# A change to a kernel

A Trainium2 kernel in raw Bass. Each change is traced through the code before it is run; then its result is given, and at the end why.

## The inputs

From the reference program:

~~~python
D_MODEL = 1024
BATCH = 1
SEQ = 512
DEPTH = 2
GRID_W = 64
Q_BLOCK = 128
ROPE_THETA = 10000.0
EPS = 1e-6
GQA_HEADS = 8
GQA_KV_HEADS = 2
GQA_GROUP = GQA_HEADS // GQA_KV_HEADS
GQA_HEAD_DIM = 64
GQA_WIDTH = GQA_HEADS * GQA_HEAD_DIM
GQA_KV_WIDTH = GQA_KV_HEADS * GQA_HEAD_DIM
MLA_HEADS = 8
MLA_Q_RANK = 256
MLA_KV_RANK = 128
MLA_NOPE_DIM = 64
MLA_ROPE_DIM = 32
MLA_V_DIM = 64
MLA_QK_DIM = MLA_NOPE_DIM + MLA_ROPE_DIM
MLA_WIDTH = MLA_HEADS * MLA_V_DIM
MIX_WIDTH = GQA_WIDTH + MLA_WIDTH
IN_SIZES = (GQA_WIDTH, GQA_KV_WIDTH, GQA_KV_WIDTH, MLA_Q_RANK, MLA_KV_RANK + MLA_ROPE_DIM)
IN_WIDTH = sum(IN_SIZES)
IN_OFFSETS = tuple(int(v) for v in np.cumsum(IN_SIZES)[:-1])
MEM_TOKENS = 256
MEM_HEADS = 4
MEM_HEAD_DIM = 128
MEM_WIDTH = MEM_HEADS * MEM_HEAD_DIM
N_EXPERTS = 16
EXPERT_FF = 512
EC_CAPACITY_FACTOR = 2
CTX_LEN = 256
N_GROUPS = 4
GROUP_W = D_MODEL // N_GROUPS
HEAD_DIM = 64
N_HEADS = GROUP_W // HEAD_DIM
NA_WIN_ROWS = 8
NA_WIN_COLS = 16
def setup_inputs(seed=0):
    out = dict(first_inputs(seed))
    for name, value in second_inputs(seed + 1).items():
        if name != "x":
            out[name + "_2"] = value
    return out
def setup_inputs(seed=0):
    import zlib
    import numpy as np
    out = dict(_drawn_inputs(seed))
    spreads = {}
    factors = {'gqa_q_norm': 3.982,
     'gqa_k_norm': 3.686,
     'mla_q_norm': 3.524,
     'out_norm_gqa': 2.927,
     'out_norm_mla': 3.155,
     'ln_mem': 8.0,
     'ln_mem_kv': 8.0,
     'ln_ffn': 3.695,
     'ln_final': 2.809,
     'norm1_g_2': 7.996,
     'norm2_g_2': 4.569,
     'na_rpb_2': 41.251,
     'sgu_ln_g_2': 8.0,
     'sgu_ln_b_2': 8.0,
     'sgu_b_2': 8.0,
     'diff_lq1_2': 8.0,
     'diff_lk1_2': 8.0,
     'diff_lq2_2': 8.0,
     'diff_lk2_2': 8.0,
     'diff_subln_g_2': 64.0,
     'final_g_2': 9.061}
    for name, (base, spread) in spreads.items():
        noise = np.random.default_rng([zlib.crc32(name.encode()), seed]).standard_normal(out[name].shape)
        drawn = base * np.exp(spread * noise) if base else spread * noise
        out[name] = __import__('jax').numpy.asarray(drawn.astype(out[name].dtype))
    for name, factor in factors.items():
        out[name] = (out[name] * factor).astype(out[name].dtype)
    return out
~~~

## The kernel

This version passes the check below. Parts that the changes do not touch are left out, as marked.

~~~python
import math
from contextlib import ExitStack
import numpy as np
import concourse.bass as bass
from concourse import mybir
from concourse.alu_op_type import AluOpType as ALU
F32 = mybir.dt.float32
F32R = mybir.dt.float32r
ACT = mybir.ActivationFunctionType
AX = mybir.AxisListType.X
ADD, MUL, SUB, MAX = ALU.add, ALU.mult, ALU.subtract, ALU.max
P = 128
D = 1024
KD = D // P
T = 512
TB = T // P
CT = 256
L = 2
EPS = 1e-6
# ... lines 20 to 22 left out
EXPERTS, CAP, FF = 16, 64, 512
PAIRS = EXPERTS // 2
# ... lines 25 to 33 left out
V1 = {}
_at = 0
for _l in range(L):
    for _n, _w in (("ln_mix", 8), ("gqa_q", 1), ("gqa_k", 1), ("mla_q", 2), ("mla_kv", 1), ("out_g", 4), ("out_m", 4),
                   ("ln_mem", 8), ("ln_mkv", 8), ("ln_ffn", 8)):
        V1[_n, _l] = _at
        _at += _w
# ... lines 41 to 47 stand in the diff
V2["cond"] = _at
_at += 16
V2["final"] = _at
# ... lines 51 to 102 left out
    feat = np.zeros((P, 2, P))
# ... lines 104 to 143 left out
BLOCKS = {}
# ... lines 145 to 151 left out
    lead, (rows, cols) = a.shape[:-2], a.shape[-2:]
# ... lines 153 to 162 left out
        self.known, self.sems, self.at = known, sems, {}
    def put(self, key, value):
        assert key not in self.at, key
        self.at[key] = value
    def after(self, key):
        sem, value = self.known[key] if self.known is not None else ("tensor_step", 1)
        return self.sems[sem], value
class Done:
    def __init__(self, steps, name):
        self.steps, self.name, self.count = steps, name, 0
    def __call__(self, *keys):
        self.count += 1
        for key in keys:
            self.steps.put(key, (self.name, self.count))
        return self.steps.sems[self.name], 1
    def meet(self, name):
        self.steps.put(("meet", name, self.name), (self.name, self.count))
        if self.steps.known is None:
            return []
        others = [self.steps.known["meet", name, o] for o in ENGINES if o != self.name]
        return [(self.steps.sems[o], value) for o, value in others if value > 0]
class Ring:
    def __init__(self, steps, name, slots):
        self.steps, self.name, self.slots, self.n, self.owner, self.former = steps, name, slots, 0, {}, None
    def take(self, key):
        slot = self.n % len(self.slots)
        self.n += 1
        self.former = self.free(self.owner[slot]) if slot in self.owner else None
        self.owner[slot] = key
        self.steps.put(("slot", self.name, key), slot)
        return self.slots[slot]
# ... lines 194 to 201 left out
    def get(self, key):
        known = self.steps.known
        return self.slots[0 if known is None else known[("slot", self.name, key)]]
# ... lines 205 to 207 left out
    def free(self, key):
        return ("free", self.name, key)
def build(nc, A, known):
    ctx = ExitStack()
    with ctx:
        def sem(name):
            return ctx.enter_context(nc.semaphore(name))
        tensor_step, vector_step, scalar_step, pool_step = (sem(n) for n in ENGINES)
        sems = dict(zip(ENGINES, (tensor_step, vector_step, scalar_step, pool_step)))
        st = Steps(known, sems)
        after = st.after
# ... lines 219 to 226 left out
        def sb(name, n, dtype=F32, stack=ctx):
            return stack.enter_context(nc.sbuf_tensor(name, [P, n], dtype))
# ... lines 229 to 234 stand in the diff
            arena = sb("arena", ARENA, stack=shared)
        weight_parts_of = [sb(f"weight_part_{i}", CHUNK, F32R) for i in range(NW)]
        def rounded(name, at, n):
# ... lines 238 to 248 left out
        def v1(name, l=None, k=0, rows=P):
            c = V1[name if l is None else (name, l)] + k
            return vec1[0:rows, c:c + 1]
# ... lines 252 to 271 left out
        PB = Ring(st, "PB", banks[0:6])
        PB.pairs = [p[:, :] for p in pairs[0:3]]
        PO = Ring(st, "PO", banks[6:8])
        W = Ring(st, "W", [w[:, :] for w in weights])
# ... lines 276 to 292 left out
        for l in range(L):
# ... lines 294 to 307 left out
            for e in range(PAIRS):
# ... lines 309 to 312 left out
                for ch in range(2):
# ... lines 314 to 328 stand in the diff
            chunk(("cos_n", l), fo[:, 0:TB * T], TB, T)
            chunk(("sin_n", l), fo[:, TB * T:2 * TB * T], TB, T)
            if l == 0:
                chunk(("dft_c", l), fo[:, 2 * TB * T:o], 4, CT)
# ... lines 333 to 338 stand in the diff
            cols("w_nv", 768)
            outs(2)
            cols("w_dv", 2048)
# ... lines 342 to 357 left out
        WF = lambda key: ("free", "W", key)
        HIGH_SLOTS = (5, 6, 7)
# ... lines 360 to 366 stand in the diff
            slot_of[key], former_of[key] = i, holder[i][1]
            holder[i] = (n, WF(key))
# ... lines 369 to 380 left out
        used = []
# ... lines 382 to 388 stand in the diff
        def turned(S, u):
            return S["PT"][u[4]] if isinstance(S["PT"], list) else S["PT"]
        B = {}
# ... lines 392 to 430 left out
        C = c(KD, CT)
        vec2 = c(N2)
        ADA = [c(48, 2) for _ in range(L)]
        G1 = [c(KD, 2) for _ in range(L)]
        G2 = [c(KD, 2) for _ in range(L)]
# ... lines 436 to 439 left out
        for l in range(L):
            c = Carve(base2)
            H = c(KD, T + CT)
# ... lines 443 to 469 left out
            c = Carve(base2 + 2 * KD * (T + CT))
# ... lines 471 to 477 stand in the diff
        def units(kind, l, pairs, blocks, heads=2):
# ... lines 479 to 513 left out
        def _(eng):
            done = Done(st, "tensor_step")
            meet = done.meet
            def weight(key):
                assert load_order[len(used)] == key, (load_order[len(used)], key)
                used.append(key)
                eng.wait_ge(*after(("w", key)))
                return as_dims(weights[slot_of[key]], dims_of[key])
# ... lines 522 to 563 left out
            def tile(key, lhs, rhs, n=T, rows=P, free=(), ring=PB, needs=()):
                o = ring.take(key)[0:rows, 0:n]
                if ring.former:
                    eng.wait_ge(*after(ring.former))
                for k, (a, b) in enumerate(zip(lhs, rhs)):
                    if needs:
                        eng.wait_ge(*after(needs[k]))
# ... lines 571 to 580 stand in the diff
                        eng.wait_ge(*after(ring.former))
                    mm(ring.get(("ms", tag))[:, 0:n], mat(ones), S["AC"].get(tag)[:, 0:n], True, False).then_inc(*done(S["AC"].free(tag)))
                    return
                eng.wait_ge(*after(("sq", tag, k)))
# ... lines 585 to 591 left out
            def norm_sums(tag, S, ks, nk, ones, n=T, ring=PO):
                for k in ks:
                    norm_sum(tag, S, k, nk, ones, n, ring)
# ... lines 595 to 662 left out
            for l in range(L):
# ... lines 664 to 730 left out
                        tile(("S", u), [S["QM"].get((l, h))[0:QK, q * P:q * P + P]], [S["KM"].get((l, h))[0:QK, :]],
                             free=(S["QM"].free((l, h)), S["KM"].free((l, h))) if q == TB - 1 else ())
# ... lines 733 to 785 left out
                    tile(("S", pu + (0,)), [S["QT"][:, j, q * P:q * P + P]], [S["KT"][:, j, :]], n=CT)
# ... lines 787 to 800 left out
                H = S["H"]
# ... lines 802 to 908 left out
                def scatter(p):
                    for ch in range(2):
                        eng.wait_ge(*after(("yc", l, p, ch)))
                    eng.wait_ge(*after(("otc", l, p)))
                    for k in range(KD):
# ... lines 914 to 921 stand in the diff
                    in_proj(p)
# ... lines 923 to 936 stand in the diff
                    if ring.former:
                        eng.wait_ge(*after(ring.former))
                    eng.wait_ge(*after(("cs",)))
                o = ring.get(("ada", l, q))
                w = weight(("ada", l, q, k))
                for g in range(4):
                    i = mm(o[32 * g:32 * g + 2, :], CS[:, k, :], w[:, 512 * g:512 * g + 512], k == 0, k == KD - 1)
                i.then_inc(*done(WF(("ada", l, q, k)), *((("out", ("ada", l, q)),) if k == KD - 1 else ())))
            def ada_turn(l, q, ring):
                eng.wait_ge(*after(("ad", l, q)))
                o = ring.take(("adT", l, q))
                if ring.former:
                    eng.wait_ge(*after(ring.former))
                for c in range(4):
                    i = tr(o[:, c * P:c * P + P], AD[:, c * P:c * P + P])
                i.then_inc(*done(("out", ("adT", l, q))))
            def norm_pairs(n, l, S, ks):
                for k in ks:
                    norm_sum((f"n{n}x", l), S, k, KD, "one1024")
                    if n == 1 or l == 0:
                        norm_sum((f"n{n}c", l), S, k, KD, "one1024", CT)
            for l in range(L):
                S = B["four", l]
# ... lines 960 to 977 stand in the diff
                        lhs = [w[:, k, P * j:P * j + P] for k in range(KD)]
                        first = key == "fa" and j == 0
                        tile((key, l, j), lhs, [H[:, k, 0:T] for k in range(KD)], needs=[("h2", ("n1x", l), k) for k in range(KD)] if first else (),
                             free=(WF((name, l)),) if j == 1 and not ctx_too and last else ())
                        if ctx_too:
                            tile((key, l, j, "c"), lhs, [H[:, k, T:T + CT] for k in range(KD)], n=CT, needs=[("h2", ("n1c", l), k) for k in range(KD)] if first else (),
                                 free=(WF((name, l)),) if j == 1 and last else ())
                    return w
# ... lines 986 to 990 left out
                def out_proj(g, ms=range(KD)):
                    Y = S["YG"]
# ... lines 993 to 997 left out
                    for m in ms:
                        lhs = [w[:, k, P * m:P * m + P] for k in range(2)]
                        end = (WF(("w_out", l, g)),) if m == KD - 1 else ()
                        tile(("o2", l, g, m), lhs, [Y[:, k, 0:T] for k in range(2)], free=() if both else end)
                        if both:
# ... lines 1003 to 1009 stand in the diff
                nb = 6 if both else 4
                for c in range(nb):
# ... lines 1012 to 1017 stand in the diff
                for j in range(2):
                    tile(("fy", l, j), [S["UV"][:, c, j, P * i:P * i + P] for i in range(2) for c in range(TB)],
                         [w[:, c, :] for w in (wc, ws) for c in range(TB)], free=(WF(("cos_n", l)), WF(("sin_n", l))) if j else ())
# ... lines 1021 to 1025 left out
                meet(("sgu", l))
                S = B["sgu", l]
# ... lines 1028 to 1033 stand in the diff
                for j in range(2):
                    for i0, cs in enumerate((range(TB), range(TB, nb))[:1 + both]):
# ... lines 1036 to 1038 left out
                        for c in cs:
                            for g in range(2):
# ... lines 1041 to 1046 stand in the diff
                        eng.wait_ge(*after(("h2", ("n1c", l), k)))
                S = B["na", l]
# ... lines 1049 to 1179 left out
        def _(eng):
# ... lines 1181 to 1183 left out
            eps = lambda rows=P: v1("eps", rows=rows)
# ... lines 1185 to 1187 left out
            def squares(tag, S, srcs, n=T, needs=None):
                for k, a in enumerate(srcs):
                    if needs:
                        eng.wait_ge(*after(needs(k)))
                    r, key = (S["AC"], tag) if k == 0 and summed_first(tag) else (S["SQ"], (tag, k))
                    s = r.take(key)
# ... lines 1194 to 1205 stand in the diff
            def copy(dst, key, src, *keys, ring=PB, **k):
                eng.wait_ge(*after(("out", key)))
                act(dst, src, **k).then_inc(*done(ring.free(key), *keys))
# ... lines 1209 to 1257 left out
            def round_tiles(dst, src, needs, keys):
                for k, (a, b) in enumerate(zip(dst, src)):
# ... lines 1260 to 1265 stand in the diff
            for l in range(L):
                S = B["mix", l]
# ... lines 1268 to 1368 left out
                H = S["H"]
# ... lines 1370 to 1402 left out
                for p in range(PAIRS):
# ... lines 1404 to 1425 left out
                    if l and p == 4:
                        eng.wait_ge(*after(("vec2",)))
                        act(CE.rearrange("p a b -> p (a b)"), v2("cond", n=16), ACT.Tanh, scale=0.5).then_inc(*done(("ce",)))
                        for i in range(L):
                            eng.wait_ge(*after(("lamd", i)))
                            act(LAM[i][:, 2:4], LAM[i][:, 0:2], ACT.Exp).then_inc(*done(("lame", i)))
# ... lines 1432 to 1449 stand in the diff
                            eng.wait_ge(*after(ring.former))
                        act(s[:, 0:(T, CT)[r]], (X, C)[r][:, k, :], ACT.Square).then_inc(*done(("sq",) + key))
            def mod_shift(n, l, H, both, parts=None):
                for r in range(2 if both else 1):
                    tag = (f"n{n}{'xc'[r]}", l)
                    cols = slice(0, T) if r == 0 else slice(T, T + CT)
                    for k in range(KD):
                        eng.wait_ge(*after(("h", tag, k)))
                        dst = H if parts is None else parts
                        act(dst[:, k, cols], H[:, k, cols], ACT.Identity, bias=ADA[l][:, (0 if n == 1 else 24) + k, r:r + 1]).then_inc(*done(("h2" if parts is None else "hh", tag, k)))
            def ada_rows(l, q, ring):
                eng.wait_ge(*after(("out", ("ada", l, q))))
                eng.wait_ge(*after(("ad0",)))
                if (l, q) != (0, 0):
                    eng.wait_ge(*after(("out", ("adT", l, q - 1) if q else ("adT", 0, 2))))
                for g in range(4):
                    act(AD[32 * g:32 * g + 2, :], ring.get(("ada", l, q))[32 * g:32 * g + 2, :]).then_inc(*done(*((("ad", l, q), ring.free(("ada", l, q))) if g == 3 else ())))
                    eng.wait_ge(scalar_step, done.count)
            for l in range(L):
# ... lines 1469 to 1490 stand in the diff
                Y = S["YG"]
# ... lines 1492 to 1516 left out
                keys = [k for j in range(2) for k in ([(("su", l, j), T)] + ([(("su", l, j, "c"), CT)] if both else []))]
# ... lines 1518 to 1526 left out
                act(yy, S["BN"][:, 0:nb, 7:8].rearrange("p a b -> p b a"), ACT.Ln, bias=eps()).then_inc(*done())
# ... lines 1528 to 1533 stand in the diff
                def high(dst, key, scale, j, i):
                    cols = (slice(0, T), slice(T, T + CT))[i]
                    eng.wait_ge(*after(("out", key)))
                    act(S[dst][:, j, cols], PB.get(key)[:, 0:(T, CT)[i]], scale=scale).then_inc(*done((key[0] + "h", l, j, i)))
# ... lines 1538 to 1684 left out
        def _(eng):
            done = Done(st, "vector_step")
            meet = done.meet
            stt = lambda o, a, s, b, p, q: eng.scalar_tensor_tensor(out=o, in0=a, scalar=s, in1=b, op0=p, op1=q)
            tt = eng.tensor_tensor
            ts = eng.tensor_scalar
            eng.wait_ge(*after(("vec1",)))
# ... lines 1692 to 1708 stand in the diff
                for k in range(len(src)):
                    keys = names(k) + ((S["Y"].free(tag),) if k == len(src) - 1 else ()) + (tuple(frees[k]) if frees else ())
                    stt(dst[k], src[k], gains(k), y, MUL, MUL).then_inc(*done(*keys))
# ... lines 1712 to 1717 left out
                    eng.tensor_reduce(s[:, 0:1], PB.get(("S", u))[:, 0:n], AX, MAX, negate=True).then_inc(*done(("nb", u)))
# ... lines 1719 to 1725 left out
                    eng.tensor_copy(pt[:, 0:blocks, :], PB.get_pair(("T", u))[:, 0:blocks * P].rearrange("p (c q) -> p c q", c=blocks)).then_inc(*done(PB.free(("T", u)), ("pt", u, 0)))
# ... lines 1727 to 1768 left out
            for l in range(L):
# ... lines 1770 to 1875 left out
                H = S["H"]
# ... lines 1877 to 1887 left out
                H = S["H"]
# ... lines 1889 to 1983 left out
                for p in range(PAIRS):
# ... lines 1985 to 2000 left out
                    if l and p == 6:
# ... lines 2002 to 2012 stand in the diff
                    tag = (f"n{n}{'xc'[r]}", l)
                    N = (T, CT)[r]
                    cols = slice(0, T) if r == 0 else slice(T, T + CT)
                    y = rstd(tag, S, PO, N)
                    for k in range(KD + 2):
                        if k < KD:
                            stt(H[:, k, cols], (X, C)[r][:, k, :], (G1, G2)[n - 1][l][:, k, r:r + 1], y, MUL, MUL).then_inc(*done(("h", tag, k), *((S["Y"].free(tag),) if k == KD - 1 else ())))
                        if parts and k >= 2:
                            eng.wait_ge(*after(("hh", tag, k - 2)))
                            stt(parts["HL"][:, k - 2, cols], H[:, k - 2, cols], ADA[l][:, 22 + k, r:r + 1], parts["HH"][:, k - 2, cols], ADD, SUB).then_inc(*done(("h2", tag, k - 2)))
            def ada_columns(l, q, ring):
                key = ("adT", l, q)
                eng.wait_ge(*after(("out", key)))
                src = ring.get(key).rearrange("p (c g r) -> p g c r", c=4, g=4)
# ... lines 2027 to 2048 stand in the diff
                    for m in ms:
                        key = ("o2", l, g, m)
                        eng.wait_ge(*after(("out", key)))
                        stt(X[:, m, :], PB.get(key), ADA[l][:, 16 + m, 0:1], X[:, m, :], MUL, ADD).then_inc(*done(PB.free(key), *((("x", ("o2", l), m),) if last else ())))
# ... lines 2053 to 2100 left out
                for j in range(2):
                    for i in range(1 + both):
                        key = ("sg", l, j, i)
                        n = (TB, 2)[i]
                        cols = (slice(0, T), slice(T, T + CT))[i]
                        eng.wait_ge(*after(("out", key)))
                        bias = v2("sgu_b", l, 128 * j, n=128).unsqueeze(1).broadcast_to([P, n, P])
                        tt(S["TM"][:, 0:n * P].rearrange("p (c q) -> p c q", c=n), PB.get(key)[:, 0:n * P].rearrange("p (c q) -> p c q", c=n), bias, ADD).then_inc(*done(PB.free(key)))
# ... lines 2109 to 2114 stand in the diff
                eng.memset(S["ZERO"], 0.0).then_inc(*done())
                def low(dst, high, key, scale, j, i):
                    cols = (slice(0, T), slice(T, T + CT))[i]
                    eng.wait_ge(*after((key[0] + "h", l, j, i)))
                    stt(S[dst][:, j, cols], PB.get(key)[:, 0:(T, CT)[i]], scale, S[high][:, j, cols], MUL, SUB).then_inc(*done(PB.free(key), (key[0] + "l", l, j, i)))
# ... lines 2120 to 2141 left out
                        eng.tensor_tensor_reduce(p[:, 0:T], PB.get(("S", u)), S["BM"].get(u), -1.0, 3.0e38, ADD, ALU.min,
                                                 s[:, 0:1]).then_inc(*done(PB.free(("S", u)), S["BM"].free(u)))
# ... lines 2144 to 2228 left out
                for n, (kind, s, i) in enumerate(order):
# ... lines 2230 to 2234 left out
                    if kind == "ff1":
                        for m in range(2 * i, 2 * i + 2):
                            N = T + CT if both else T
# ... lines 2238 to 2241 left out
                    for m in range(4 * i, 4 * i + 4):
                        key = ("f2", l, s, m)
                        eng.wait_ge(*after(("out", key)))
                        stt(X[:, m, :], PB.get(key), ADA[l][:, 40 + m, 0:1], X[:, m, :], MUL, ADD).then_inc(*done(PB.free(key), *((("x", ("ff", l), m),) if s == SLABS - 1 else ())))
                        if both:
                            key = ("f2c", l, s, m)
# ... lines 2248 to 2254 stand in the diff
        @block.gpsimd
        def _(eng):
# ... lines 2257 to 2260 left out
            def cosine(key, rkey, S, tab_c, rows=P, ring="QR"):
# ... lines 2262 to 2264 left out
                    eng.wait_ge(*after(S["TA"].former))
# ... lines 2266 to 2278 stand in the diff
                for other in meet(("mix", l)):
# ... lines 2280 to 2300 left out
                for c in range(TB):
                    for kh in range(2):
                        cols = slice(512 * kh, 512 * kh + 512)
                        eng.wait_ge(*after(("hnc", l, c, kh)))
                        eng.tensor_tensor(S["HNL"][:, c, cols], S["HN"][:, c, cols], S["HNH"][:, c, cols], SUB).then_inc(*done(("hnl", l, c, kh)))
# ... lines 2306 to 2319 stand in the diff
                    eng.wait_ge(*other)
# ... lines 2321 to 2359 left out
def small_vectors(v):
# ... lines 2361 to 2363 left out
    one = np.zeros((P, N1), f)
# ... lines 2365 to 2367 left out
    for l in range(L):
        for name, src in (("ln_mix", "ln_mix"), ("mla_q", "mla_q_norm"), ("mla_kv", "mla_kv_norm"), ("out_g", "out_norm_gqa"),
                          ("out_m", "out_norm_mla"), ("ln_mem", "ln_mem"), ("ln_mkv", "ln_mem_kv"), ("ln_ffn", "ln_ffn")):
# ... lines 2371 to 2373 left out
        put(two, V2["norm1", l], tiles(v["norm1_g_2"][l]))
        put(two, V2["norm2", l], tiles(v["norm2_g_2"][l]))
# ... lines 2376 to 2380 left out
        put(two, V2["lam", l], np.tile(np.concatenate([v[n][l] for n in ("diff_lq1_2", "diff_lk1_2", "diff_lq2_2", "diff_lk2_2")]), (P, 1)))
# ... lines 2382 to 2387 stand in the diff
WEIGHTS = ["w_in", "w_q_b", "w_kv_b", "w_o", "w_mem_q", "w_mem_kv", "w_mem_o", "w_router", "w_gate", "w_up", "w_down",
           "ada_w_2", "w_in_2", "w_out_2", "w_ff1_2", "w_ff2_2"]
def kernel(**inputs):
# ... lines 2391 to 2401 left out
    bias = v["na_rpb_2"][..., off]
# ... lines 2403 to 2406 left out
    def program(known):
        nc = bacc.Bacc("TRN2", target_bir_lowering=False, num_devices=1)
        A = {n[3:]: nc.dram_tensor(n, a.shape, F32, kind="ExternalInput").ap() for n, a in arrays.items()}
        A["out"] = nc.dram_tensor("out_x", (D, T), F32, kind="ExternalOutput").ap()
# ... lines 2411 to 2416 left out
~~~

## The check

Each version is built for the chip and then run in the instruction-level simulator with its race detector on. The run must end, and the outputs must be finite and agree with the reference within bounds. A version can fail by a data race, a semaphore race, a deadlock, NaN or inf, wrong values, a read of memory that it has not written, or a refusal by the build. The simulator fills memory that was never written with NaN and refuses most reads of bytes that still belong to an earlier tile.

## Change 1, to the kernel above

~~~diff
--- before.py
+++ after.py
@@ -41,7 +41,8 @@
 V1["ln_final"] = _at
 _at += 8
 V1["eps"] = _at
-_at += 1
+V1["eps_squared"] = _at + 1
+_at += 2
 N1 = _at
 V2 = {}
 _at = 0
@@ -229,6 +230,7 @@
         mats = sb("mats", len(MATS) * P)
         vec1 = sb("vec1", N1)
         ident_rounded = sb("ident_rounded", P, F32R)
+        final = sb("final_scales", 3 * KD)
         X = sb("x", KD * T)[:, :].rearrange("p (k t) -> p k t", k=KD)
         with ExitStack() as shared:
             weights = [sb(f"weight_{i}", CHUNK, stack=shared) for i in range(NW)]
@@ -314,15 +316,17 @@
                     for hf in range(2):
                         packed(("w_down", l, e, ch, hf), "w_down", (l, 2 * e + hf), ch, 4, 512)
         for l in range(L):
-            if l == 0:
-                for q in range(3):
+            def conditioned(q):
+                if l == 0:
                     for k in range(KD):
                         ada_chunk(l, q, k)
+            conditioned(0)
             def cols(name, c):
                 packed((name, l), "w_in_2", (l,), c // 256, KD, 256)
             def outs(g):
                 packed(("w_out", l, g), "w_out_2", (l,), g, 2, 1024)
             cols("w_four", 0)
+            conditioned(1)
             fo = A["k_fourier"]
             o = 2 * TB * T + 4 * CT
             chunk(("feat", l), fo[:, o:o + 256], 256)
@@ -333,6 +337,7 @@
             cols("w_u", 1024)
             cols("w_sv", 1280)
             outs(0)
+            conditioned(2)
             chunk(("w_s", l), A["sgu_wT"][l], 4, P)
             cols("w_nq", 256)
             cols("w_nk", 512)
@@ -360,7 +365,9 @@
         LOADED = [i for i in range(NW) if i not in HIGH_SLOTS]
         is_split = lambda key: key[0] in ("w_in", "w_o", "w_mkv", "w_mq", "w_mo", "ff1", "ff2")
         def may_fill_all(key):
-            return (key[0] in ("w_gate", "w_up", "w_down") and not (key[2] == PAIRS - 1 and key[0] != "w_gate")) or key[:2] == ("ada", 0)
+            return (key[0] in ("w_gate", "w_up", "w_down") and not (key[2] == PAIRS - 1 and key[0] != "w_gate")) or key[:2] == ("ada", 0) \
+                or (key[0] in ("w_four", "feat", "cos_n", "sin_n", "dft_c", "w_u", "w_sv", "w_s", "w_nq", "w_nk", "w_nv") and key[1] == 0) \
+                or key in (("w_out", 0, 0), ("w_out", 0, 2))
         slot_of, former_of, high_of, high_former, loads, holder = {}, {}, {}, {}, [0] * NW, [(-1, None)] * NW
         for n, key in enumerate(load_order):
             i = min(range(NW) if may_fill_all(key) else LOADED, key=lambda z: holder[z][0])
@@ -382,7 +389,10 @@
         def common(c, tag, sq=3, sums=1):
             parts = dict(SQ=c.ring("SQ" + tag, sq, T), Y=c.ring("Y" + tag, 2, T), N=c(T), SUMS=c(sums, T))
             return dict(parts, AC=Ring(st, "AC" + tag, [parts["SUMS"][:, i, :] for i in range(sums)]))
-        summed_first = lambda tag: tag[0] in ("mem", "moe", "fin1", "fin2", "n2x", "n2c") or tag in (("mix", 1), ("n1x", 1), ("n1c", 1))
+        def summed_first(tag):
+            if tag in (("mix", 1), ("n1x", 0)):
+                return 4
+            return KD - 1 if tag[0] in ("mem", "moe", "fin1", "fin2", "n2x", "n2c") or tag in (("n1x", 1), ("n1c", 1)) else 0
         def paired(c, tag, nk, p_slots, t_slots, spread=None):
             return dict(RB=Ring(st, "RB" + tag, spread) if spread else c.ring("RB" + tag, 1, T), RS=c.ring("RS" + tag, 3, 8), PR=c.ring("PR" + tag, p_slots, nk),
                         PT=[c.ring(f"PT{h}" + tag, n, nk // P, P) for h, n in enumerate(t_slots)], ST=c.ring("ST" + tag, 6, 1))
@@ -471,7 +481,6 @@
             b.update(H=c(KD, T + CT), **common(c, f".ff{l}", 2, 2))
             B["ff", l] = b
         B["fin2"] = common(Carve(base2), ".fin2", 2)
-        B["fin1"] = B["moe", 1]
         def v2(name, l=None, k=0, rows=P, n=1):
             o = V2[name if l is None else (name, l)] + k
             return vec2[0:rows, o:o + n]
@@ -571,10 +580,10 @@
                     i = mm(o, a, b, k == 0, k == len(lhs) - 1)
                 i.then_inc(*done(("out", key), *free))
             def norm_sum(tag, S, k, nk, ones, n=T, ring=PO):
-                first = nk - 2 if summed_first(tag) else 0
-                if k < first:
+                first = summed_first(tag)
+                if k < first - 1:
                     return
-                if k == nk - 2 and first:
+                if first and k == first - 1:
                     eng.wait_ge(*after(("summed", tag)))
                     ring.take(("ms", tag))
                     if ring.former:
@@ -914,8 +923,8 @@
                         tile(("sc", l, p, k), [y[:, k * P:k * P + P] for y in (S["YH"], S["YL"])], [S["OT"].get((l, p))] * 2,
                              free=(("scattered", l, p), S["OT"].free((l, p))) if k == KD - 1 else ())
                         if p == PAIRS - 1 and k >= 2:
-                            norm_sum(nxt, S, k - 2, KD, "one1024")
-                nxt = ("fin1",) if l else ("mix", 1)
+                            norm_sum(nxt, NS, k - 2, KD, "one1024")
+                nxt, NS = (("n1x", 0), B["four", 0]) if l else (("mix", 1), S)
                 for half in range(2):
                     gather(0, half)
                 for p in range(PAIRS):
@@ -923,14 +932,18 @@
                     if p + 2 < PAIRS:
                         gather(p // 2 + 1, p % 2)
                     routes(p)
+                    if l and p == PAIRS - 1:
+                        meet("block2")
                     if p + 2 >= PAIRS:
                         scatter(p - 1)
                     turn_hidden(p)
                     if 0 < p < PAIRS - 2:
                         scatter(p - 1)
                     down(p)
+                if l:
+                    norm_sums(("n1c", 0), NS, range(KD), KD, "one1024", CT)
                 scatter(PAIRS - 1)
-                norm_sums(nxt, S, range(KD - 2, KD), KD, "one1024")
+                norm_sums(nxt, NS, range(KD - 2, KD), KD, "one1024")
             def ada(l, q, k, ring):
                 if k == 0:
                     ring.take(("ada", l, q))
@@ -960,18 +973,17 @@
                 H = S["H"]
                 if l == 0:
                     for k in range(KD):
-                        ada(0, 0, k, PB)
-                    meet("block2")
-                    norm_pairs(1, l, S, range(KD))
-                    for k in range(KD):
-                        ada(0, 1, k, PB)
+                        ada(0, 0, k, PO)
                     ada_turn(0, 0, PB)
-                    for k in range(KD):
-                        ada(0, 2, k, PB)
-                    ada_turn(0, 1, PB)
-                    ada_turn(0, 2, PB)
-                meet(("four", l))
+                else:
+                    meet(("four", l))
                 both = l == 0
+                def project_apart(key, name):
+                    w = weight((name, l))
+                    for part, cols, n, tag in (("", slice(0, T), T, "n1x"), ("c", slice(T, T + CT), CT, "n1c")):
+                        for j in range(2):
+                            tile((key, l, j, "c") if part else (key, l, j), [w[:, k, P * j:P * j + P] for k in range(KD)], [H[:, k, cols] for k in range(KD)], n=n,
+                                 needs=[("h2", (tag, l), k) for k in range(KD)] if j == 0 else (), free=(WF((name, l)),) if part and j else ())
                 def project(key, name, js=range(2), ctx_too=True, last=True, w=None):
                     w = weight((name, l)) if w is None else w
                     for j in js:
@@ -1003,7 +1015,13 @@
                             tile(("o2c", l, g, m), lhs, [Y[:, k, T:T + CT] for k in range(2)], n=CT, free=end)
                         if g == 3 and m >= 2:
                             norm_pairs(2, l, S, [m - 2])
-                project("fa", "w_four", ctx_too=both)
+                if both:
+                    project_apart("fa", "w_four")
+                    norm_sums(("fin1",), S, range(KD), KD, "one1024")
+                    for k in range(KD):
+                        ada(0, 1, k, PO)
+                else:
+                    project("fa", "w_four", ctx_too=False)
                 wf = weight(("feat", l))
                 for key in [("fac", l, j, i) for j in range(2) for i in range(1 + both)]:
                     eng.wait_ge(*after(key))
@@ -1012,6 +1030,8 @@
                     for j in range(2):
                         tile(("uv", l, c, j), [S["AT"][:, j, c * P:c * P + P]], [wf[:, 0:256]], n=256,
                              free=(WF(("feat", l)),) if (c, j) == (nb - 1, 1) else ())
+                if both:
+                    ada_turn(0, 1, PB)
                 wc, ws = weight(("cos_n", l)), weight(("sin_n", l))
                 for key in [("uvc", l, c, j) for c in range(nb) for j in range(2)]:
                     eng.wait_ge(*after(key))
@@ -1028,6 +1048,9 @@
                 project("su", "w_u", ctx_too=both)
                 project_rows("sv", "w_sv", nb)
                 out_proj(0)
+                if both:
+                    for k in range(KD):
+                        ada(0, 2, k, PO)
                 w = weight(("w_s", l))
                 for key in [("vs", l, c) for c in range(nb)]:
                     eng.wait_ge(*after(key))
@@ -1041,6 +1064,8 @@
                                 i = mm(o[64 * g:64 * g + 64, (c - cs[0]) * P:(c - cs[0] + 1) * P],
                                        S["VS"][:, c, 64 * (2 * j + g):64 * (2 * j + g) + 64], w[:, 2 * j + g, :])
                         i.then_inc(*done(("out", ("sg", l, j, i0)), *((WF(("w_s", l)),) if j == 1 and i0 == both else ())))
+                if both:
+                    ada_turn(0, 2, PB)
                 meet(("na", l))
                 if not both:
                     for k in range(KD):
@@ -1194,12 +1219,12 @@
                     if r.former:
                         eng.wait_ge(*after(r.former))
                     act(s[:, 0:n], a, ACT.Square).then_inc(*done(("sq", tag, k)))
-            def root(tag, S, ring=PO, n=T):
+            def root(tag, S, ring=PO, n=T, bias=None):
                 eng.wait_ge(*after(("out", ("ms", tag))))
                 y = S["Y"].take(tag)[:, 0:n]
                 if S["Y"].former:
                     eng.wait_ge(*after(S["Y"].former))
-                act(y, ring.get(("ms", tag))[:, 0:n], ACT.Ln, bias=eps()).then_inc(*done())
+                act(y, ring.get(("ms", tag))[:, 0:n], ACT.Ln, bias=eps() if bias is None else bias).then_inc(*done())
                 eng.wait_ge(scalar_step, done.count)
                 act(y, y, ACT.Exp, scale=-0.5).then_inc(*done(("y", tag)))
                 eng.wait_ge(scalar_step, done.count)
@@ -1260,6 +1285,10 @@
                     eng.wait_ge(*after(needs(k)))
                     act(a, b).then_inc(*done(keys(k)))
             exp_set()
+            eng.wait_ge(*after(("final_squares",)))
+            act(final[:, 0:KD], final[:, KD:2 * KD], ACT.Ln).then_inc(*done())
+            eng.wait_ge(scalar_step, done.count)
+            act(final[:, 0:KD], final[:, 0:KD], ACT.Exp, scale=0.5).then_inc(*done(("final_root",)))
             eng.wait_ge(*after(("mats",)))
             act(ident_rounded[:, :], mat("ident")).then_inc(*done(("ident_rounded",)))
             squares(("mix", 0), B["mix", 0], [X[:, k, :] for k in range(KD)], needs=lambda k: ("xin", k // 2))
@@ -1432,18 +1461,29 @@
                 exp_set()
                 if l == 0:
                     split_high(("w_in", 1, 0))
-                squares(("fin1",) if l else ("mix", 1), S, [X[:, k, :] for k in range(KD)], needs=lambda k: ("x", ("moe", l), k))
-            S = B["fin1"]
-            root(("fin1",), S)
-            for other in meet("block2"):
-                eng.wait_ge(*other)
+                S4 = B["four", 0]
+                if l:
+                    for other in meet("block2"):
+                        eng.wait_ge(*other)
+                    eng.wait_ge(*after(("ctx",)))
+                    squares(("n1c", 0), S4, [C[:, k, :] for k in range(KD)], n=CT)
+                    eng.wait_ge(*after(("final_scale",)))
+                    for k in range(KD):
+                        eng.wait_ge(*after(("x", ("moe", l), k)))
+                        r, key = (S4["AC"], ("n1x", 0)) if k == 0 else (S4["SQ"], (("n1x", 0), k))
+                        s = r.take(key)
+                        if r.former:
+                            eng.wait_ge(*after(r.former))
+                        act(s, X[:, k, :], ACT.Square, scale=final[:, k:k + 1]).then_inc(*done(("sq", ("n1x", 0), k)))
+                else:
+                    squares(("mix", 1), S, [X[:, k, :] for k in range(KD)], needs=lambda k: ("x", ("moe", l), k))
             def mod_squares(n, l, S, both):
-                src = ("x", "fin1") if (n, l) == (1, 0) else ("x", ("ff", 0)) if n == 1 else ("x", ("o2", l))
-                csrc = None if (n, l) == (1, 0) else ("c", ("ff", 0)) if n == 1 else ("c", ("o2", l))
+                src = ("x", ("ff", 0)) if n == 1 else ("x", ("o2", l))
+                csrc = ("c", ("ff", 0)) if n == 1 else ("c", ("o2", l))
                 for k in range(KD):
                     for r in range(1 + both):
                         key = ((f"n{n}{'xc'[r]}", l), k)
-                        eng.wait_ge(*after(("ctx",) if r and not csrc else (src, csrc)[r] + (k,)))
+                        eng.wait_ge(*after((src, csrc)[r] + (k,)))
                         ring, rkey = (S["AC"], key[0]) if k == 0 and summed_first(key[0]) else (S["SQ"], key)
                         s = ring.take(rkey)
                         if ring.former:
@@ -1469,22 +1509,34 @@
                 both = l == 0
                 S = B["four", l]
                 H = S["H"]
-                mod_squares(1, l, S, True)
-                root(("n1x", l), S)
-                root(("n1c", l), S, n=CT)
-                if l == 0:
-                    for q in range(3):
-                        ada_rows(0, q, PB)
-                for other in meet(("four", l)):
-                    eng.wait_ge(*other)
-                mod_shift(1, l, H, True)
+                if l:
+                    mod_squares(1, l, S, True)
+                    root(("n1x", l), S)
+                    root(("n1c", l), S, n=CT)
+                    for other in meet(("four", l)):
+                        eng.wait_ge(*other)
+                    mod_shift(1, l, H, True)
+                else:
+                    root(("n1c", 0), S, n=CT)
+                    root(("n1x", 0), S, bias=v1("eps_squared"))
+                    ada_rows(0, 0, PO)
+                    mod_shift(1, 0, H, True)
+                    squares(("fin1",), S, [X[:, k, :] for k in range(KD)])
+                    root(("fin1",), S)
                 def pair_copy(dst, key, keys, ctx_too, js=range(2), **k):
                     for j in js:
                         copy(dst[:, j, 0:T], (key, l, j), PB.get((key, l, j)), (keys, l, j, 0), **k)
                         if ctx_too:
                             copy(dst[:, j, T:T + CT], (key, l, j, "c"), PB.get((key, l, j, "c"))[:, 0:CT], (keys, l, j, 1), **k)
                 nb = 6 if both else 4
-                pair_copy(S["AT"], "fa", "fac", both)
+                if both:
+                    for i, (cols, n) in enumerate(((slice(0, T), T), (slice(T, T + CT), CT))):
+                        for j in range(2):
+                            key = ("fa", l, j, "c") if i else ("fa", l, j)
+                            copy(S["AT"][:, j, cols], key, PB.get(key)[:, 0:n], ("fac", l, j, i))
+                    ada_rows(0, 1, PO)
+                else:
+                    pair_copy(S["AT"], "fa", "fac", False)
                 for c in range(nb):
                     for j in range(2):
                         copy(S["UV"][:, c, j, :], ("uv", l, c, j), PB.get(("uv", l, c, j))[:, 0:256], ("uvc", l, c, j))
@@ -1528,6 +1580,8 @@
                 eng.wait_ge(scalar_step, done.count)
                 act(yy, yy, ACT.Exp, scale=-0.5).then_inc(*done(("bny", l)))
                 eng.wait_ge(scalar_step, done.count)
+                if both:
+                    ada_rows(0, 2, PO)
                 for other in meet(("na", l)):
                     eng.wait_ge(*other)
                 S = B["na", l]
@@ -1692,17 +1746,31 @@
             for l in range(L):
                 ts(v1("gqa_q", l), v1("gqa_q", l), 64 ** -0.5, None, MUL).then_inc(*done())
             eng.wait_ge(vector_step, done.count)
-            def newton(y, m, n, *keys, src_free=()):
+            gf = vec1[:, V1["ln_final"]:V1["ln_final"] + KD]
+            tt(final[:, KD:2 * KD], gf, gf, MUL).then_inc(*done())
+            eng.wait_ge(vector_step, done.count)
+            ts(final[:, KD:2 * KD], final[:, KD:2 * KD], EPS, None, ADD).then_inc(*done(("final_squares",)))
+            eng.wait_ge(*after(("final_root",)))
+            s = final[:, 0:KD], final[:, 2 * KD:3 * KD]
+            eng.reciprocal(s[1], s[0]).then_inc(*done())
+            eng.wait_ge(vector_step, done.count)
+            tt(s[1], s[1], final[:, KD:2 * KD], MUL).then_inc(*done())
+            eng.wait_ge(vector_step, done.count)
+            tt(s[0], s[0], s[1], ADD).then_inc(*done())
+            eng.wait_ge(vector_step, done.count)
+            ts(s[0], s[0], 0.5, None, MUL).then_inc(*done(("final_scale",)))
+            eng.wait_ge(vector_step, done.count)
+            def newton(y, m, n, *keys, src_free=(), eps=EPS):
                 stt(n, y, -0.5, y, MUL, MUL).then_inc(*done())
                 eng.wait_ge(vector_step, done.count)
-                stt(n, m, EPS, n, ADD, MUL).then_inc(*done(*src_free))
+                stt(n, m, eps, n, ADD, MUL).then_inc(*done(*src_free))
                 eng.wait_ge(vector_step, done.count)
                 stt(y, n, 1.5, y, ADD, MUL).then_inc(*done(*keys))
                 eng.wait_ge(vector_step, done.count)
-            def rstd(tag, S, ring=PO, n=T):
+            def rstd(tag, S, ring=PO, n=T, eps=EPS):
                 eng.wait_ge(*after(("y", tag)))
                 y = S["Y"].get(tag)[:, 0:n]
-                newton(y, ring.get(("ms", tag))[:, 0:n], S["N"][:, 0:n], src_free=(ring.free(("ms", tag)),))
+                newton(y, ring.get(("ms", tag))[:, 0:n], S["N"][:, 0:n], src_free=(ring.free(("ms", tag)),), eps=eps)
                 return y
             def apply(tag, S, src, dst, gains, names, n=T, ring=PO, frees=()):
                 y = rstd(tag, S, ring, n)
@@ -2002,11 +2070,9 @@
                         conditions_done()
                 if l == 0:
                     split_low(("w_in", 1, 0))
+                begun = meet("block2") if l else []
                 combine(PAIRS - 1)
-            S = B["fin1"]
-            tag = ("fin1",)
-            apply(tag, S, [X[:, k, :] for k in range(KD)], [X[:, k, :] for k in range(KD)], lambda k: v1("ln_final", None, k), lambda k: (("x", "fin1", k),))
-            for other in meet("block2"):
+            for other in begun:
                 eng.wait_ge(*other)
             def mod_norm(n, l, S, H, both, parts=None):
                 for r in range(2 if both else 1):
@@ -2027,22 +2093,32 @@
                 for r in range(2):
                     tt(ADA[l][:, 16 * q:16 * q + 16, r].rearrange("p (g c) -> p g c", g=4), src[:, :, :, r], v2("ada_b", l, 16 * q, n=16).rearrange("p (g c) -> p g c", g=4), ADD).then_inc(*done(*((ring.free(key),) if r else ())))
                     eng.wait_ge(vector_step, done.count)
-            def ada_gains(l):
+            def ada_gain(l, n):
+                g, at, name = ((G1, 8, "norm1"), (G2, 32, "norm2"))[n - 1]
                 for r in range(2):
-                    stt(G1[l][:, :, r], ADA[l][:, 8:16, r], 1.0, v2("norm1", l, n=8), ADD, MUL).then_inc(*done())
-                    eng.wait_ge(vector_step, done.count)
-                    stt(G2[l][:, :, r], ADA[l][:, 32:40, r], 1.0, v2("norm2", l, n=8), ADD, MUL).then_inc(*done(*((("adag", l),) if r else ())))
-                    eng.wait_ge(vector_step, done.count)
+                    stt(g[l][:, :, r], ADA[l][:, at:at + 8, r], 1.0, v2(name, l, n=8), ADD, MUL).then_inc(*done(*((("adag", l, n),) if r else ())))
+                eng.wait_ge(vector_step, done.count)
             for l in range(L):
                 both = l == 0
-                if l == 0:
-                    for q in range(3):
-                        ada_columns(0, q, PB)
-                    ada_gains(0)
-                for other in meet(("four", l)):
-                    eng.wait_ge(*other)
                 S = B["four", l]
-                mod_norm(1, l, S, S["H"], True)
+                if l:
+                    for other in meet(("four", l)):
+                        eng.wait_ge(*other)
+                    mod_norm(1, l, S, S["H"], True)
+                else:
+                    yc = rstd(("n1c", 0), S, PO, CT)
+                    y = rstd(("n1x", 0), S, PO, T, EPS * EPS)
+                    ada_columns(0, 0, PB)
+                    ada_gain(0, 1)
+                    tt(final[:, 2 * KD:3 * KD], G1[0][:, :, 0], gf, MUL).then_inc(*done())
+                    eng.wait_ge(vector_step, done.count)
+                    for k in range(KD):
+                        stt(S["H"][:, k, 0:T], X[:, k, :], final[:, 2 * KD + k:2 * KD + k + 1], y, MUL, MUL).then_inc(*done(("h", ("n1x", 0), k), *((S["Y"].free(("n1x", 0)),) if k == KD - 1 else ())))
+                    for k in range(KD):
+                        stt(S["H"][:, k, T:T + CT], C[:, k, :], G1[0][:, k, 1:2], yc, MUL, MUL).then_inc(*done(("h", ("n1c", 0), k), *((S["Y"].free(("n1c", 0)),) if k == KD - 1 else ())))
+                    tag = ("fin1",)
+                    apply(tag, S, [X[:, k, :] for k in range(KD)], [X[:, k, :] for k in range(KD)], lambda k: v1("ln_final", None, k), lambda k: (("x", "fin1", k),))
+                    ada_columns(0, 1, PB)
                 nb = 6 if both else 4
                 def add_out(g, ms=range(KD)):
                     last = g == 3
@@ -2109,6 +2185,9 @@
                         eng.wait_ge(vector_step, done.count)
                         tt(S["YG"][:, j, cols], S["TM"][:, 0:n * P], S["U"][:, j, cols], MUL).then_inc(*done(("y2", l, 2, j, i)))
                         eng.wait_ge(vector_step, done.count)
+                if both:
+                    ada_columns(0, 2, PB)
+                    ada_gain(0, 2)
                 for other in meet(("na", l)):
                     eng.wait_ge(*other)
                 S = B["na", l]
@@ -2248,7 +2327,8 @@
                             eng.wait_ge(*after(("out", key)))
                             stt(C[:, m, :], PB.get(key)[:, 0:CT], ADA[l][:, 40 + m, 1:2], C[:, m, :], MUL, ADD).then_inc(*done(PB.free(key), *((("c", ("ff", l), m),) if s == SLABS - 1 else ())))
                 if l == 0:
-                    ada_gains(1)
+                    ada_gain(1, 1)
+                    ada_gain(1, 2)
             tag = ("fin2",)
             S = B["fin2"]
             apply(tag, S, [X[:, k, :] for k in range(KD)], [X[:, k, :] for k in range(KD)], lambda k: v2("final", None, k), lambda k: (("xo", k),))
@@ -2266,13 +2346,14 @@
                 eng.tensor_tensor(a, S[ring].get(rkey)[0:rows, :], tab_c[0:rows, :], MUL).then_inc(*done(("ta", rkey)))
                 eng.wait_ge(pool_step, done.count)
             def add_squares(S, tags):
-                for k in range(1, KD - 1):
+                first = summed_first(tags[0][0])
+                for k in range(1, first):
                     for tag, n in tags:
                         if k == 1:
                             eng.wait_ge(*after(("sq", tag, 0)))
                         eng.wait_ge(*after(("sq", tag, k)))
                         a = S["AC"].get(tag)[:, 0:n]
-                        eng.tensor_tensor(a, a, S["SQ"].get((tag, k))[:, 0:n], ADD).then_inc(*done(S["SQ"].free((tag, k)), *((("summed", tag),) if k == KD - 2 else ())))
+                        eng.tensor_tensor(a, a, S["SQ"].get((tag, k))[:, 0:n], ADD).then_inc(*done(S["SQ"].free((tag, k)), *((("summed", tag),) if k == first - 1 else ())))
                         eng.wait_ge(pool_step, done.count)
             for l in range(L):
                 S = B["mix", l]
@@ -2306,14 +2387,17 @@
                 if l:
                     eng.dma_start(vec2, A["vec2"]).then_inc(small[("vec2",)], 16)
                     eng.dma_start(C, A["ctx"].rearrange("(k p) t -> p k t", p=P)).then_inc(small[("ctx",)], 16)
-                add_squares(B["moe", l], [(("fin1",) if l else ("mix", 1), T)])
+                if l == 0:
+                    add_squares(B["moe", l], [(("mix", 1), T)])
             for other in meet("block2"):
                 eng.wait_ge(*other)
+            add_squares(B["four", 0], [(("n1x", 0), T)])
+            add_squares(B["four", 0], [(("fin1",), T)])
             for l in range(L):
                 if l:
                     add_squares(B["four", l], [(("n1x", l), T), (("n1c", l), CT)])
-                for other in meet(("four", l)):
-                    eng.wait_ge(*other)
+                    for other in meet(("four", l)):
+                        eng.wait_ge(*other)
                 for other in meet(("sgu", l)):
                     eng.wait_ge(*other)
                 for other in meet(("na", l)):
@@ -2382,6 +2466,7 @@
         put(two, V2["subln", l], np.tile(v["diff_subln_g_2"][l], 2)[:, None])
     put(one, V1["ln_final"], tiles(v["ln_final"]))
     one[:, V1["eps"]] = EPS
+    one[:, V1["eps_squared"]] = EPS * EPS
     put(two, V2["cond"], np.stack([tiles(v["c_2"][0]), tiles(v["c_ctx_2"])], 2).reshape(P, -1))
     put(two, V2["final"], tiles(v["final_g_2"]))
     return one, two
~~~

### Trace

1. Hunks in order.
 - `V1["eps_squared"]` adds a column to `vec1`; `final` is a new SBUF tensor of 24 columns.
 - Load order: `conditioned(0)`, `w_four`, `conditioned(1)`, ..., `outs(0)`, `conditioned(2)`, `w_s`. `may_fill_all` opens slots 5..7 to layer-0 four/sgu/na keys.
 - `summed_first` returns a count (4, 7 or 0); `B["fin1"]` goes.
 - Tensor: `norm_sum` thresholds, earlier `meet("block2")`, `n1c` sums before the last scatter, ada rows in PO, `project_apart`, and no `meet(("four", 0))`.
 - Scalar: root of `final`, weighted squares, new order of roots, `ada_rows` in PO.
 - Vector: `final` arithmetic, an `eps` argument, split gains, `fin1` applied after H.
 - Pool: `add_squares` bounds and new calls; host: the new column.

2. `norm_sum` and `add_squares` counts. For 7, pool adds k = 1..6 and signals `summed` at 6. Tensor takes the bank at k = 6 and adds sq 7 directly, so all eight squares appear. For 4, pool adds 1..3, tensor takes at k = 3, then uses sq 4..7. For 0, `first and ...` is false and all k go the ordinary way. No square is lost or counted twice.

3. Does the scatter of layer 0 now wait in a circle? At scatter k = 5, `norm_sum(.., 3)` waits for `summed`, which needs x 0..3. Those need sc tiles 0..3, already issued. At k = 6 it waits for sq 4, hence sc 4, issued. PB has 6 slots, emptied by `combine(PAIRS-1)`, which waits for nothing later than those tiles in the printed lines. `split_high(("w_in", 1, 0))` precedes the squares on scalar, but `split_low` already stood ahead of this combine. No cycle.

4. Algebra of the fused norm. First norm: x·g/sqrt(m+e). The second divides by sqrt(M/(m+e)+e), with M = mean(x²g²). The product is x·g/sqrt(M + e·m + e²). The code squares x·sqrt(g²+e), whose mean is M+e·m, and adds `EPS * EPS` both in the `Ln` bias and in `newton`. It multiplies by `G1*gf`. This is exact.

5. Who writes `final`? Vector, after `("vec1",)`, writes columns 8..15 and signals `final_squares`. Scalar writes 0..7 by Ln then Exp 0.5, with a wait between, and signals `final_root`. Vector takes the reciprocal into 16..23, multiplies by the squares, adds and halves: (r + a/r)/2. Each step has a vector wait. Scalar waits for `final_scale` before using column k as `scale`. Columns 16..23 are rewritten much later and read after a wait. a ≥ 1e-6, so nothing is infinite.

6. Early `meet("block2")`. Tensor's count is taken before scatter(6); vector's before `combine(PAIRS-1)`. Can scalar overwrite something live? Its early writes are only `S4["SQ"]` and `S4["AC"]`, and its own order puts them after its work on the last pair. Y, AT and H are written after `ms` of `n1x`, whose last matmul follows scatter(PAIRS-1). So only SQ/AC against `YH`, `YL` and `OT` could collide. The addresses of those carves are left out, and no printed line shows an overlap.

7. Does tensor hang at `norm_sums(("n1c", 0), ...)` before scatter(PAIRS-1)? It needs scalar squares of C. Those need tensor's count before scatter(6), vector's before the last combine, pool's after its loop, and `ctx`, which pool's queue starts earlier. None needs scatter(PAIRS-1). SQ slots are released by these same sums. Closed.

8. PO has two slots. Takes: n1c, n1x, ada(0,0), fin1, ada(0,1), then ada(0,2). ada(0,0) needs ms n1c free: `yc = rstd(...)` does it. fin1 needs ms n1x free: the next rstd. ada(0,1) needs ada(0,0) free: `ada_rows(0, 0, PO)` at g = 3. `ada_rows` frees in PO and `ada_columns` in PB, matching tensor's rings.

9. Layer-0 start by engine. Tensor: ada(0,0), turn, project, fin1 sums. Scalar: roots, `ada_rows(0,0)`, `mod_shift`, fin1 squares, root. Vector: rstds, columns, gain, H, then fin1. `ada_turn(0,0)` waits for rows, which wait for ada(0,0). Tensor's fin1 sums come after four project tiles, which with adT fit six PB slots. Scalar copies `fa` only after root fin1, which needs no PB release. No cycle.

10. Y has two slots: n1c, n1x, fin1. fin1's former is n1c, freed at k = 7 of the C loop. N is used by three Newton steps in turn on vector, each fenced. AC for fin1 is the second of two slots, n1x's being the first.

11. X hazards. Vector reads X for H, then `apply` writes X in place. Scalar's fin1 squares precede `y` of fin1, for which `apply` waits. `add_out` follows on vector, after ADA 16..31 from `ada_columns(0,1)`. ADA 0..15 suffices for `G1` and shift; 32..47 and `G2` come before the wait at `na`, before the second norm.

12. Second and third ada groups. Twelve uv tiles pass six PB slots while scalar first does `ada_rows(0,1)`; that needs ada(0,1) and adT(0,0), both earlier. `ada_turn(0,1)` follows the uv tiles. Scalar's `ada_rows(0,2)` follows `bny`; tensor's ada(0,2) follows `out_proj(0)`, which vector must drain before the sg tiles anyway. AD is guarded by adT(0,1).

13. Weight assertion: ada0 ×8, w_four, ada1 ×8, feat, ..., w_u, w_sv, w_out 0, ada2 ×8, w_s equals tensor's order. `w_four` is released at the context j = 1 tile, its last reader. Slot formers come from `holder`; the handling of high parts is left out.

14. The `four` meeting is removed on all four engines for layer 0, so counts and names agree. `("adag", l)` is renamed; no printed line waits for it. SBUF grows about 100 bytes per partition.

15. Weighing: no printed line yields a failure. The riskiest access is scalar's early SQ/AC write while scatter(PAIRS-1) still reads; the printed waits cover every later write. The closing line for H and Y is the wait for `("ms", ("n1x", 0))`. The forecast is a pass, with the hidden carve addresses as the remaining risk.

Verdict before the run: it passes the check (chance of passing: 72 in 100).

### Result

The version passed the check.

## Why change 1 passed

A near version deadlocked:

~~~text
DeadlockException: Deadlock detected!
simulate(): machine quiescent with 13 timeline(s) still parked — deadlock:
  Core 0: DVE waits for PE, PE waits for ACT, ACT waits for DVE.
  Core 0: DVE is stuck at I-23810 (TensorTensor, kernel.py:2023): tensor_step (Sem100) is 957 and must be >= 966. PE I-8079 (Matmult, kernel.py:570) would add 1, but comes 1 instruction after I-8078, where PE is stuck; 876 more instructions would add to it.
[cut]
~~~

From that version to this one:

~~~diff
--- before.py
+++ after.py
@@ -2071,6 +2071,7 @@
                 if l == 0:
                     split_low(("w_in", 1, 0))
+                begun = meet("block2") if l else []
                 combine(PAIRS - 1)
-            for other in meet("block2"):
+            for other in begun:
                 eng.wait_ge(*other)
             def mod_norm(n, l, S, H, both, parts=None):
~~~

The rule comes from the code: `meet` publishes the engine's count at the moment it is called and returns the other engines' counts. Scalar, vector and pool wait for the returned counts of `"block2"`; tensor calls `meet("block2")` and waits for none of them.

Tensor runs `norm_sums(("n1c", 0), NS, range(KD), KD, "one1024", CT)` before `scatter(PAIRS - 1)`. Those sums wait for scalar's squares of `C`, and scalar issues them only after `for other in meet("block2")`. Vector's published count must therefore not include work that needs the last scatter.

`begun = meet("block2") if l else []` stands before `combine(PAIRS - 1)`, so the count excludes that combine. The waits in `for other in begun` still come after it, ahead of vector's block-2 writes.

In the near version vector called `meet("block2")` after the combine. Scalar then waited for combine steps, the combine waited for the last scatter's tiles, and tensor stood in front of that scatter. The message prints this circle: DVE waits for PE, PE waits for ACT, ACT waits for DVE. `tensor_step` stood at 957 and had to reach 966, nine more. Likely these are the eight n1c sums and the first `sc` tile; the message does not name the pair.

The skill pages put an unsatisfiable set of semaphore waits among the usual causes of a hang.

On a chip. No chip run of this version is shown, and a pass in the simulator leaves that open.

The trace in hindsight. The forecast was right. Step 7 decided it: it placed "vector's before the last combine" and found that nothing the n1c squares need requires scatter(PAIRS-1). That is the edge the near version broke.

Step 6 is false where it says "Y, AT and H are written after `ms` of `n1x`": the first Y write is in `root(("n1c", 0), S, n=CT)`, which waits for `ms` of n1c. Scalar has by then passed its waits for `("x", ("moe", l), k)` up to k = 7, so the write still follows the last scatter. Step 15 repeats this with "The closing line for H and Y is the wait for `("ms", ("n1x", 0))`".

Step 6 also left the SQ/AC overlap with `YH`, `YL` and `OT` to omitted carve lines; the passing check settles it for the simulator.

To carry over. When an engine-wide rendezvous is moved ahead of the tail of a phase, check for each engine that the count it publishes leaves out every step that depends, directly or through other engines, on work that some engine issues only after its wait on that rendezvous.
